# A change to a kernel

A Trainium2 kernel in Tile. Each change is traced through the code before it is run; then its result is given, and at the end why.

## The inputs

From the reference program:

~~~python
D_MODEL = 1024
BATCH = 1
SEQ = 512
DEPTH = 1
HGRN_HEADS = 8
HGRN_DK = 128
HGRN_DV = D_MODEL // HGRN_HEADS
HGRN_KEY_WIDTH = HGRN_HEADS * HGRN_DK
HGRN_WIDTH = HGRN_HEADS * HGRN_DV
HGRN_CHUNK = 64
HYENA_WIDTH = D_MODEL
HYENA_SHORT = 3
HYENA_BANDS = 16
HYENA_EMB = 1 + 2 * HYENA_BANDS
HYENA_FILTER_HIDDEN = 64
HYENA_MIN_DECAY = -math.log(1e-2) / 1.5
HYENA_MAX_DECAY = -math.log(1e-2) / 0.3
PEER_HEADS = 8
PEER_NKEYS = 128
PEER_EXPERTS = PEER_NKEYS * PEER_NKEYS
PEER_QDIM = 256
PEER_TOPK = 16
PEER_TOKEN_BLOCK = 128
N_BRANCHES = 2
IN_SPLITS = (HGRN_KEY_WIDTH, 2 * HGRN_KEY_WIDTH, 3 * HGRN_KEY_WIDTH,
             3 * HGRN_KEY_WIDTH + HGRN_WIDTH, 3 * HGRN_KEY_WIDTH + 2 * HGRN_WIDTH,
             3 * HGRN_KEY_WIDTH + 2 * HGRN_WIDTH + 3 * HYENA_WIDTH)
IN_COLS = 3 * HGRN_KEY_WIDTH + 2 * HGRN_WIDTH + 3 * HYENA_WIDTH + N_BRANCHES * D_MODEL
RMS_EPS = 1e-6
kernel_name = "hgrn2_hyena_peer_hybrid_block"
~~~

The reference program's inputs, by name, type and shape:

~~~text
x: float32 [1, 512, 1024]
norm_mix_g: float32 [1, 1024]
w_in: float32 [1, 1024, 10240]
hgrn_lb_logits: float32 [2, 1024]
hgrn_norm_g: float32 [1, 128]
hyena_conv_w: float32 [1, 3, 3072]
hyena_conv_b: float32 [1, 3072]
filt_w1: float32 [1, 33, 64]
filt_b1: float32 [1, 64]
filt_freq1: float32 [1, 64]
filt_w2: float32 [1, 64, 64]
filt_b2: float32 [1, 64]
filt_freq2: float32 [1, 64]
filt_w3: float32 [1, 64, 2048]
filt_decay: float32 [1, 2048]
hyena_bias: float32 [1, 1024]
w_branch_a: float32 [1, 1024, 1024]
w_branch_b: float32 [1, 1024, 1024]
w_out: float32 [1, 1024, 1024]
norm_ffn_g: float32 [1, 1024]
peer_w_q: float32 [1, 1024, 2048]
peer_subkeys: float32 [1, 8, 2, 128, 128]
peer_u: float32 [1, 16384, 1024]
peer_v: float32 [1, 16384, 1024]
norm_final_g: float32 [1024]
~~~

## The kernel

This version passes the check below. Parts that the changes do not touch are left out, as marked.

~~~python
import math
from contextlib import ExitStack
from itertools import chain, islice
import numpy as np
import concourse.bass as bass
import concourse.tile as tile
from concourse import mybir
F32 = mybir.dt.float32
F32R = mybir.dt.float32r
I32 = mybir.dt.int32
U32 = mybir.dt.uint32
U8 = mybir.dt.uint8
BF16 = mybir.dt.bfloat16
AF = mybir.ActivationFunctionType
ALU = mybir.AluOpType
AX = mybir.AxisListType
PSUM = bass.MemoryType.PSUM
DRAM = bass.MemoryType.DRAM
P = 128
L = 512
D = 1024
KB = D // P
TB = L // P
HEADS = 8
NK = 128
TOPK = 16
EPS = 1e-6
LEVELS = (128, 64, 32, 16, 8, 4, 2)
PAIRS = [(a, b) for a in range(TOPK) for b in range(TOPK) if (a + 1) * (b + 1) <= TOPK]
NPAIR = len(PAIRS)
NEG = -3.0e38
VEC = {}
# ... lines 33 to 38 left out
NVEC = _o
_c2 = (np.array([2 * math.pi - 6.28125], np.float32).view(np.uint32) & np.uint32(0xFFFFF000)).view(np.float32)[0]
TWO_PI = (6.28125, float(_c2), float(2 * math.pi - 6.28125 - float(_c2)))
PI_IN = float(np.float32(3.1415925))
class Ctx:
    pass
def weave(main, fill, per):
    spent = 0.0
    for c in main:
        spent += c or 0.0
        while spent >= per:
            spent -= per
            next(fill, None)
    for _ in fill:
        pass
def mixed(main, fill, n):
    for i, c in enumerate(main):
        yield c
        if i % n == n - 1:
            yield next(fill, 0.0)
    yield from fill
def advance(gen, cost):
    while cost > 0:
        cost -= next(gen, cost)
def run(gen):
    for _ in gen:
        pass
def split(nc, hi, lo, src, eng=None):
    nc.scalar.copy(hi, src)
    return (eng or nc.vector).tensor_sub(lo, src, hi).ins
def mm3(nc, out, terms, stop=True, late=0):
    n = len(terms)
    for i, ((ah, al), (bh, bl)) in enumerate(terms):
        nc.tensor.matmul(out, ah, bh, start=(i == 0), stop=False)
        nc.tensor.matmul(out, *((al, bh) if late else (ah, bl)), start=False, stop=False)
    for i, ((ah, al), (bh, bl)) in enumerate(terms):
        nc.tensor.matmul(out, *((ah, bl) if late else (al, bh)), start=False, stop=(stop and i == n - 1))
def vcol(C, name, i=0, n=1):
    o, w = VEC[name]
    return C.vec[:, o + i : o + i + n]
def log_table(C, after=None):
    if after is None:
        return C.nc.scalar.preload_act_table_set("natural_log_exp_and_others").ins
    with C.tc.issue_after(after):
        return C.nc.scalar.preload_act_table_set("natural_log_exp_and_others").ins
def rstd_from(C, out, ms, scale):
    C.nc.scalar.activation(out, ms, AF.Ln, scale=scale, bias=C.eps)
    C.nc.scalar.activation(out, out, AF.Exp, scale=-0.5)
def fetch_w(C, src):
    raw = C.wraw.tile([P, KB, P], F32, name="wraw")
    C.nc.sync.dma_start(raw, src)
    return raw
def load_w(C, src, raw=None, eng=None):
    nc = C.nc
    if raw is None:
        raw = fetch_w(C, src)
    hi = C.whi.tile([P, KB, P], F32R, name="whi")
    lo = C.whi.tile([P, KB, P], F32R, name="wlo")
    split(nc, hi, lo, raw, eng)
    return hi, lo
def proj(C, src, xh, xl, eng=None):
    hi, lo = load_w(C, src, eng=eng)
    ps = C.ps_mm.tile([P, L], F32, name="ps_mm")
    mm3(C.nc, ps, [((hi[:, k], lo[:, k]), (xh[:, k], xl[:, k])) for k in range(KB)])
    return ps
def proj_halves(C, srcs, xh, xl, between=None, raws=(None, None)):
    made = []
    for src, raw in zip(srcs, raws):
        hi, lo = load_w(C, src, raw)
        made.append((hi, lo, C.ps_mm.tile([P, L], F32, name="ps_mm")))
    for half in range(2):
        ts_ = slice(half * L // 2, (half + 1) * L // 2)
        for hi, lo, ps in made:
            mm3(C.nc, ps[:, ts_], [((hi[:, k], lo[:, k]), (xh[:, k, ts_], xl[:, k, ts_])) for k in range(KB)])
        if half == 0 and between:
            between()
    return [ps for _, _, ps in made]
def block_kernel(tc, a):
    nc = tc.nc
    with ExitStack() as ctx:
        const = ctx.enter_context(tc.tile_pool(name="const", bufs=1))
        ident = const.tile([P, P], F32, name="ident")
        ones = const.tile([P, P], F32, name="ones")
        nc.vector.memset(ones, 1.0)
        vec = const.tile([P, NVEC], F32, name="vec")
        nc.scalar.dma_start(ident, a["ident"])
        epsc = const.tile([P, 1], F32, name="epsc")
        nc.vector.memset(epsc, EPS)
        C = Ctx()
        C.fetch_vec = lambda: nc.scalar.dma_start(vec, a["vec"])
        C.nc, C.tc, C.a, C.ident, C.ones, C.vec, C.eps = nc, tc, a, ident, ones, vec, epsc
        C.outer = ctx
        dp = ctx.enter_context(tc.tile_pool(name="dram", bufs=1, space=DRAM))
        C.Gd = dp.tile([12, P, P * 32], F32, name="Gd")
        C.hd = dp.tile([L, D], F32, name="hd")
        C.kept = dp.tile([KEPT, P, 2, ND], F32, name="kept")
# ... lines 135 to 137 left out
def turn(C, xn, xh, xl, tb):
    nc = C.nc
    ts_ = slice(tb * P, tb * P + P)
    for half in range(2):
        pt = C.ps_x.tile([P, 512], F32, name="ps_x")
        for j in range(4):
            k = half * 4 + j
            nc.tensor.transpose(pt[:, j * P : j * P + P], xn[:, k * P : k * P + P], C.ident)
        ks = slice(half * 4, half * 4 + 4)
        src = pt.rearrange("p (j t) -> p j t", j=4)
        C.turned = nc.scalar.copy(xh[:, ks, ts_], src).ins
        nc.vector.tensor_sub(xl[:, ks, ts_], src, xh[:, ks, ts_])
FIRST_CONV = (8, 16)
def mixer(C):
    nc, tc, a = C.nc, C.tc, C.a
    wctx = C.wctx = ExitStack()
    C.wraw = wctx.enter_context(tc.tile_pool(name="wraw", bufs=3))
    C.whi = wctx.enter_context(tc.tile_pool(name="whi", bufs=2))
    C.ps_mm = wctx.enter_context(tc.tile_pool(name="ps_mm", bufs=3, space=PSUM))
    C.xctx = ExitStack()
    C.ps_x = C.xctx.enter_context(tc.tile_pool(name="ps_x", bufs=5, space=PSUM))
    xctx = ExitStack()
    xp = xctx.enter_context(tc.tile_pool(name="xp", bufs=1))
    xh = xp.tile([P, KB, L], F32R, name="xh")
    xl = xp.tile([P, KB, L], F32R, name="xl")
    with tc.tile_pool(name="norm", bufs=1) as n1, tc.tile_pool(name="norm2", bufs=TB) as n2:
        log_table(C)
        C.fetch_vec()
        gm = n1.tile([1, D], F32, name="gm")
        gps = [C.ps_x.tile([P, 512], F32, name="ps_x") for _ in range(2)]
        xns, raws = [], []
        for tb in range(TB):
            xn = n2.tile([P, D], F32, name="xn")
            nc.sync.dma_start(xn, a["x"][tb * P : tb * P + P])
            xns.append(xn)
            if tb == 0:
                nc.scalar.dma_start(gm, a["g_mix"])
                for c, pg in enumerate(gps):
                    nc.tensor.matmul(pg, C.ones[0:1], gm[:, c * 512 : c * 512 + 512], start=True, stop=True)
            elif tb < 3:
                raws.append(fetch_w(C, a["w_in"][40 + FIRST_CONV[tb - 1]]))
        for tb, xn in enumerate(xns):
            rs = token_rstd(C, n2, xn, "nrs")
            for c, pg in enumerate(gps):
                xc = xn[:, c * 512 : c * 512 + 512]
                nc.vector.scalar_tensor_tensor(xc, xc, rs, pg, op0=ALU.mult, op1=ALU.mult)
            turn(C, xn, xh, xl, tb)
    rctx = ExitStack()
    branch = rctx.enter_context(tc.tile_pool(name="branch", bufs=1, side="right"))
    C.yb = mg = branch.tile([P, KB, L], F32, name="yb")
    gctx = ExitStack()
    gbp = gctx.enter_context(tc.tile_pool(name="gates_b", bufs=1, side="right"))
    gts = [gbp.tile([P, L], F32, name=f"gt{db}") for db in range(4)]
    def gates_b():
        for db in range(KB):
            ps = proj(C, a["w_in"][72 + db], xh, xl)
            nc.scalar.activation(gts[db], ps, AF.Sigmoid)
            yield
    fill = gates_b()
    with ExitStack() as c2:
        hyena(C, c2, xh, xl, raws, fill)
    with tc.tile_pool(name="gb", bufs=1) as cp:
        gts += [cp.tile([P, L], F32, name=f"gt{db}") for db in range(4, KB)]
        next(fill)
        yh = cp.tile([P, KB, L], F32R, name="yh")
        yl = cp.tile([P, KB, L], F32R, name="yl")
# ... lines 204 to 210 left out
    ap = rctx.enter_context(tc.tile_pool(name="branch_a", bufs=1, side="right"))
    ya = ap.tile([P, KB, L], F32, name="ya")
    ga = ap.tile([P, KB, L], F32, name="ga")
    with ExitStack() as c2:
        rest = hgrn(C, c2, xh, xl, ya, ga)
    with tc.tile_pool(name="yah", bufs=1, side="right") as yp:
        yh = yp.tile([P, KB, L], F32R, name="yah")
        yl = yp.tile([P, KB, L], F32R, name="yal")
        for k in range(KB):
            split(nc, yh[:, k], yl[:, k], ya[:, k])
        run(rest)
        log_table(C, nc.scalar.activation(ga, ga, AF.Sigmoid).ins)
        xctx.close()
        C.woctx = ExitStack()
        wo = C.wo = C.woctx.enter_context(tc.tile_pool(name="wo", bufs=1))
        mh = wo.tile([P, KB, L], F32R, name="mgh")
        ml = wo.tile([P, KB, L], F32R, name="mgl")
        C.wos = []
        w2 = C.woctx.enter_context(tc.tile_pool(name="gwa", bufs=2))
        for db in range(KB):
            ps = proj(C, a["w_a"][db], yh, yl)
            t = w2.tile([P, L], F32, name="gt")
# ... lines 233 to 239 left out
def load_wo(C, pool, c):
    nc = C.nc
    if c % 2 == 0:
        C.wos.append((pool.tile([P, KB, 2 * P], F32R, name=f"woh{c}"), pool.tile([P, KB, 2 * P], F32R, name=f"wol{c}")))
    hi, lo = C.wos[c // 2]
    o = (c % 2) * P
    raw = C.wraw.tile([P, KB, P], F32, name="wraw")
    nc.sync.dma_start(raw, C.a["w_o"][c])
    split(nc, hi[:, :, o : o + P], lo[:, :, o : o + P], raw)
def reverse(ap):
    step, n = ap.ap[1]
    return bass.AP(ap.tensor, ap.offset + step * (n - 1), [ap.ap[0], [-step, n]])
def hyena(C, ctx, xh, xl, raws, fill):
    nc, tc, a = C.nc, C.tc, C.a
    cp = ctx.enter_context(tc.tile_pool(name="hyc", bufs=1))
    w2 = ctx.enter_context(tc.tile_pool(name="hyw", bufs=2))
    HC = 256
    FH = 64
    NJ = HC // P
    H = L // 2
    LOW = 32
    def one_row(name):
        t = cp.tile([P, HC], F32R, name=name)
        nc.vector.memset(t.bitcast(F32), 0.0)
        return t
    def split_row(t, src):
        nc.scalar.copy(t[0:1], src)
        nc.vector.tensor_sub(t[LOW : LOW + 1], src, t[0:1])
    first = dict(zip(FIRST_CONV, proj_halves(C, (None, None), xh, xl, raws=raws)))
    def conv(dst, blk):
        ps = first.pop(blk, None) or proj(C, a["w_in"][40 + blk], xh, xl)
        nc.scalar.activation(dst, ps, AF.Identity, scale=vcol(C, "cw1", blk), bias=vcol(C, "cb", blk))
        nc.vector.scalar_tensor_tensor(dst[:, 1:], ps[:, : L - 1], vcol(C, "cw0", blk), dst[:, 1:], op0=ALU.mult, op1=ALU.add)
        nc.vector.scalar_tensor_tensor(dst[:, : L - 1], ps[:, 1:], vcol(C, "cw2", blk), dst[:, : L - 1], op0=ALU.mult, op1=ALU.add)
    dft = {}
    hid2 = cp.tile([2 * FH, L], F32R, name="hid2")
    alt = cp.tile([P, H + 2], F32R, name="alt")
    altc = cp.tile([P, 1], F32R, name="altc")
    def setup(once):
        for name, w in (("ce", H + 2), ("so", H), ("co", H), ("se", H), ("coT", H), ("soT", H + 2)):
            hi = cp.tile([P, 2, w], F32R, name=name + "h")
            lo = cp.tile([P, 2, w], F32R, name=name + "l")
            for t in range(2):
                raw = once.tile([P, L], F32, name="dftraw", tag="ow", bufs=3)[:, :w]
# ... lines 284 to 286 left out
        raw = once.tile([P, L], F32, name="dftraw", tag="ow", bufs=3)
# ... lines 288 to 293 left out
        zT = w2.tile([P, L], F32, name="zT", tag="x1")[:33]
        nc.sync.dma_start(zT, a["zT"])
        fw1 = once.tile([33, FH], F32, name="fw1")
        nc.sync.dma_start(fw1, a["f_w1"])
        fw2 = once.tile([FH, FH], F32, name="fw2")
        nc.sync.dma_start(fw2, a["f_w2"])
        def sine_layer(dst, ps, b, q):
            arg = once.tile([P, L], F32, name="arg", tag="ow", bufs=3)[:FH]
            kf = once.tile([P, L], F32, name="kf", tag="ow", bufs=3)[:FH]
            nc.vector.tensor_scalar(arg, ps, vcol(C, b)[:FH], vcol(C, q)[:FH], op0=ALU.add, op1=ALU.mult)
            MAGIC = 1.5 * 2.0**23
            nc.vector.tensor_scalar(kf, arg, 1.0 / (2 * math.pi), MAGIC, op0=ALU.mult, op1=ALU.add)
            nc.vector.tensor_scalar(kf, kf, -MAGIC, None, op0=ALU.add)
            for c in TWO_PI:
                nc.vector.scalar_tensor_tensor(arg, kf, -c, arg, op0=ALU.mult, op1=ALU.add)
            nc.vector.tensor_scalar(arg, arg, PI_IN, -PI_IN, op0=ALU.min, op1=ALU.max)
            nc.scalar.activation(dst, arg, AF.Sin)
        hid1 = w2.tile([P, L], F32, name="hid1", tag="vv")[:FH]
        ps = C.ps_x.tile([P, L], F32, name="ps_x")
        nc.tensor.matmul(ps[:FH], fw1, zT, start=True, stop=True)
        sine_layer(hid1, ps[:FH], "f_b1", "f_q1")
        ps = C.ps_x.tile([P, L], F32, name="ps_x")
        nc.tensor.matmul(ps[:FH], fw2, hid1, start=True, stop=True)
        hid = w2.tile([P, L], F32, name="hid", tag="vv")[:FH]
# ... lines 318 to 320 left out
    def ft(dst, mat, fb, src, mid=None):
        mh, ml = dft[mat]
        sl = slice(fb * P, fb * P + P)
        mm3(nc, dst, [((mh[:, t, sl], ml[:, t, sl]), (src[0][:, t], src[1][:, t])) for t in range(2)], stop=mid is None, late=1)
        if mid is not None:
            nc.tensor.matmul(dst, alt[:, sl], mid, start=False, stop=True)
    def nyquist(dst, src, mid):
        for t in range(2):
            nc.tensor.matmul(dst, altc, src[0][:, t], start=(t == 0), stop=False)
            nc.tensor.matmul(dst, altc, src[1][:, t], start=False, stop=False)
        nc.tensor.matmul(dst, alt[:, 0:1], mid, start=False, stop=True)
    def psum(w=HC):
        return C.ps_x.tile([P, L], F32, name="ps_x")[:, :w]
    def hl(pool, shape, name, **kw):
        tag = kw.pop("tag", name)
        return (pool.tile(shape, F32R, name=name + "h", tag=tag + "h", **kw),
                pool.tile(shape, F32R, name=name + "l", tag=tag + "l", **kw))
    um, YN = one_row("um"), one_row("YN")
    mid = [one_row(f"fm{q}") for q in range(2)]
    for half in range(D // HC):
        x0 = cp.tile([P, NJ, L], F32, name="x0")
        u = cp.tile([P, NJ, L], F32, name="u")
        us = hl(cp, [P, 2, HC], "us")
        ud = hl(cp, [P, 2, HC], "ud")
        for j in range(NJ):
            cb = half * NJ + j
            x1 = w2.tile([P, L], F32, name="x1")
            vv = w2.tile([P, L], F32, name="vv")
# ... lines 349 to 352 left out
            sd = w2.tile([P, 2, H], F32, name="sd", bufs=1)
# ... lines 354 to 361 left out
            js = slice(j * P, j * P + P)
            for q, dst in enumerate((us, ud)):
                split(nc, dst[0][:, :, js], dst[1][:, :, js], pt[:, q * HC : q * HC + HC].rearrange("p (t c) -> p t c", t=2))
            pm = psum(P)
# ... lines 366 to 368 left out
        if half == 0:
            with tc.tile_pool(name="hyo", bufs=1, side="right") as once:
                setup(once)
        fw3 = w2.tile([2 * FH, 2, HC], F32, name="fw3", bufs=1)
# ... lines 373 to 375 left out
        fw3h = w2.tile([2 * FH, 2, HC], F32R, name="fw3h", bufs=1)
        fw3l = w2.tile([2 * FH, 2, HC], F32R, name="fw3l", bufs=1)
# ... lines 378 to 380 left out
        decb = w2.tile([P, 2, HC], F32, name="decb", bufs=1)
        with tc.issue_after(C.turned):
            for dr in range(2):
                o = dr * D + half * HC
                nc.scalar.dma_start(decb[:, dr], a["f_decay"][:, o : o + HC].to_broadcast([P, HC]))
            nc.scalar.activation(decb, decb, AF.Abs)
        pm_ = w2.tile([P, 2, 4, HC], F32, name="pm", bufs=1)
        for t in range(TB):
            win = w2.tile([P, 2, HC], F32, name="win")
# ... lines 390 to 402 left out
        for q in range(2):
            fh, fl = hl(cp, [P, 4, HC], f"f{q}")
            for o, op in ((0, ALU.add), (2, ALU.subtract)):
                t_ = w2.tile([P, 2, HC], F32, name="fold", tag="win")
                nc.vector.tensor_tensor(t_, pm_[:, q, 0:2], pm_[:, q, 2:4], op=op)
                split(nc, fh[:, o : o + 2], fl[:, o : o + 2], t_)
                fold.append((fh[:, o : o + 2], fl[:, o : o + 2]))
        ps_, pd_, ms_, md_ = fold
        kA, kB = [], []
        for fb in range(4):
            odd, b = fb // 2, fb % 2
            ps = psum()
            ft(ps, "co" if odd else "ce", b, pd_ if odd else ps_, None if odd else mid[0])
            k_ = cp.tile([P, HC], F32, name=f"kA{fb}")
            if fb == 0:
                nc.scalar.activation(k_, ps, AF.Identity, scale=vcol(C, "kscale"))
            else:
                nc.scalar.mul(k_, ps, 2.0 / 1024)
            kA.append(k_)
            ps = psum()
            ft(ps, "so" if odd else "se", b, ms_ if odd else md_, mid[1] if odd else None)
            k_ = cp.tile([P, HC], F32, name=f"kB{fb}")
            nc.scalar.mul(k_, ps, 2.0 / 1024)
            kB.append(k_)
        kN = w2.tile([1, HC], F32, name="kN", bufs=1)
        ps = psum()
# ... lines 429 to 432 left out
        for fb in range(4):
            odd, b = fb // 2, fb % 2
            ru = psum()
            ft(ru, "co" if odd else "ce", b, ud if odd else us, None if odd else um)
            su = psum()
            ft(su, "so" if odd else "se", b, us if odd else ud, um if odd else None)
            t1 = w2.tile([P, HC], F32, name="t1")
            t2 = w2.tile([P, HC], F32, name="t2")
# ... lines 441 to 444 left out
            t3 = w2.tile([P, HC], F32, name="t3", tag="t1")
            t4 = w2.tile([P, HC], F32, name="t4", tag="t2")
# ... lines 447 to 453 left out
        yn = w2.tile([1, HC], F32, name="yn", bufs=1)
        nc.vector.tensor_mul(yn, un[:1], kN)
        split_row(YN, yn)
        for j in range(NJ):
# ... lines 458 to 461 left out
            for b in range(2):
                for Y, fb, mat in ((Yr, b, "ce"), (Yi, 2 + b, "soT")):
                    terms.append(((Y[0][:, fb, cs], Y[1][:, fb, cs]), (dft[mat][0][:, b], dft[mat][1][:, b])))
            mm3(nc, pe, terms, stop=False)
            nc.tensor.matmul(pe, YN[:, cs], alt, start=False, stop=True)
            po = psum(H)
            terms = []
            for b in range(2):
                for Y, fb, mat in ((Yr, 2 + b, "coT"), (Yi, b, "se")):
                    terms.append(((Y[0][:, fb, cs], Y[1][:, fb, cs]), (dft[mat][0][:, b], dft[mat][1][:, b])))
            mm3(nc, po, terms)
            y = w2.tile([P, L], F32, name="yconv")
            ya_ = w2.tile([P, H], F32, name="yodd")
# ... lines 475 to 480 left out
def hgrn(C, ctx, xh, xl, ya, ga):
    nc, tc, a = C.nc, C.tc, C.a
    cp = ctx.enter_context(tc.tile_pool(name="hgc", bufs=1))
    lb = cp.tile([P, HEADS], F32, name="lb")
    omlb = cp.tile([P, HEADS], F32, name="omlb")
    lbs = cp.tile([P, HEADS], F32, name="lbs")
    mx = cp.tile([P, HEADS], F32, name="lbmx")
    e0 = cp.tile([P, 2, HEADS], F32, name="lbe")
# ... lines 489 to 497 left out
    masks = cp.tile([P, len(LEVELS), P], U8, name="masks")
    with tc.tile_pool(name="mskf", bufs=1) as mp:
        mf = mp.tile([P, len(LEVELS), P], F32, name="mf")
        nc.scalar.dma_start(mf, a["masks"])
        nc.vector.tensor_copy(masks, mf)
    smask = cp.tile([P, L], F32, name="smask")
    nc.scalar.dma_start(smask, a["smask"])
    w1 = ctx.enter_context(tc.tile_pool(name="hgw1", bufs=1))
    w2 = ctx.enter_context(tc.tile_pool(name="hgw", bufs=2))
    def ap(t, off, dims):
        base = t[:]
        return bass.AP(base.tensor, base.offset + off, [base.ap[0]] + dims)
    st = {}
    def project(hd):
        raw = w2.tile([P, 4, L], F32, name="raw")
        for j, blk in enumerate((8 + hd, 16 + hd, hd, 32 + hd)):
            ps = proj(C, a["w_in"][blk], xh, xl)
            nc.scalar.copy(raw[:, j], ps)
            yield
        st[hd] = [raw]
    def values(hd):
        ps = proj(C, a["w_in"][24 + hd], xh, xl)
        vT = w1.tile([P, L], F32, name="vT")
        nc.scalar.copy(vT, ps)
        st[hd].append(vT)
    def transposed(hd):
        vT = st[hd].pop()
        pt = C.ps_x.tile([P, L], F32, name="ps_x")
        for t in range(TB):
            nc.tensor.transpose(pt[:, t * P : t * P + P], vT[:, t * P : t * P + P], C.ident)
        vh = w2.tile([P, TB, P], F32, name="vh")
        nc.scalar.copy(vh, pt.rearrange("p (t c) -> p t c", t=TB))
        st[hd].insert(1, vh)
    def gates():
        for db in range(KB):
            ps = proj(C, a["w_in"][64 + db], xh, xl)
            nc.scalar.copy(ga[:, db], ps)
            yield
    def sigmoids(hd):
        raw = st[hd][0]
        KQ = w2.tile([P, 3, L], F32, name="KQ")
        sg = w1.tile([P, 2, L], F32, name="sg")
        so = w2.tile([P, 2, L], F32, name="so")
        lf = w1.tile([P, 2, L + 1], F32, name="lf")
# ... lines 542 to 550 left out
    def scores(hd):
        raw, vh, KQ, so, lf = st[hd]
        Z = w1.tile([P, 2, L], F32, name="Z")
        nc.vector.tensor_tensor_scan(Z[:, 0], smask, lf[:, 0, 1:], 0.0, op0=ALU.mult, op1=ALU.add)
        nc.vector.tensor_tensor_scan(Z[:, 1], lf[:, 1, :L], smask, 0.0, op0=ALU.add, op1=ALU.mult)
        sct = w2.tile([P, 4, P], F32, name="sct")
        ksum = w1.tile([P, L], F32, name="ksum")
        nc.vector.tensor_add(ksum, KQ[:, 0], KQ[:, 2])
        pd = C.ps_x.tile([P, L], F32, name="ps_x")
# ... lines 560 to 562 left out
        nc.scalar.copy(sct, pd.rearrange("p (c t) -> p c t", c=4))
        yield 2.0
        tot = w1.tile([P, 2, 4], F32, name="tot")
        nc.vector.tensor_copy(tot[:, 0], Z[:, 0, P - 1 :: P])
        nc.vector.tensor_add(tot[:, 1], Z[:, 1, P - 1 :: P], lf[:, 1, P::P])
        edec = w1.tile([P, 2, 4], F32, name="edec")
        nc.scalar.activation(edec, tot, AF.Exp)
        EZ = w1.tile([P, 2, L], F32, name="EZ")
        E0 = w1.tile([P, 2, L], F32, name="E0")
        nc.vector.tensor_tensor(EZ.rearrange("p d (c i) -> p d c i", i=P), tot[:, :, :, None].to_broadcast([P, 2, 4, P]),
                                Z.rearrange("p d (c i) -> p d c i", i=P), op=ALU.subtract)
        nc.scalar.activation(EZ, EZ, AF.Exp)
        nc.scalar.activation(E0, Z, AF.Exp)
        nc.vector.tensor_mul(EZ, KQ[:, 0:2], EZ)
        nc.vector.tensor_mul(E0, KQ[:, 1:3], E0)
        yield 4.0
        S = w1.tile([P, 2, 3, P], F32, name="S")
        for dr in range(2):
            src = EZ[:, 0] if dr == 0 else E0[:, 1]
            pt = C.ps_x.tile([P, L], F32, name="ps_x")
            for j in range(3):
                c = j + dr
                nc.tensor.transpose(pt[:, j * P : j * P + P], src[:, c * P : c * P + P], C.ident)
            KT = w1.tile([P, 3, P], F32, name=f"KT{dr}")
            nc.scalar.copy(KT, pt[:, : 3 * P].rearrange("p (j k) -> p j k", j=3))
            pst = C.ps_x.tile([P, L], F32, name="ps_x")
            for j in range(3):
                c = j + dr
                nc.tensor.matmul(pst[:, j * P : j * P + P], KT[:, j], vh[:, c], start=True, stop=True)
            p3 = pst.rearrange("p (j k) -> p j k", k=P)
            order = (0, 1, 2) if dr == 0 else (2, 1, 0)
            prev = None
            for j in order:
                c = j + dr
                if prev is None:
                    nc.vector.tensor_copy(S[:, dr, j], p3[:, j])
                else:
                    nc.vector.scalar_tensor_tensor(S[:, dr, j], S[:, dr, prev], edec[:, dr, c : c + 1], p3[:, j],
                                                   op0=ALU.mult, op1=ALU.add)
                prev = j
            yield 1.4 * dr
        for li, m in enumerate(LEVELS):
            hm, nb = m // 2, L // m
            Dt = w2.tile([P, 2, L], F32, name="Dt")
            KM = w2.tile([P, 2, L], F32, name="KM")
            h5 = lambda t: t.rearrange("p d (n s i) -> p d n s i", s=2, i=hm)
            ref = ap(Z, hm - 1, [[L + 1, 2], [m, nb], [0, hm]])
            z5, d5, k5 = h5(Z), h5(Dt), h5(KM)
            q5 = KQ.rearrange("p d (n s i) -> p d n s i", s=2, i=hm)
# ... lines 612 to 617 left out
            pl = C.ps_x.tile([P, L], F32, name="ps_x")
# ... lines 619 to 621 left out
            nc.vector.copy_predicated(sct, masks[:, li : li + 1, :].to_broadcast([P, 4, P]),
                                      pl.rearrange("p (c t) -> p c t", c=4))
            yield 3.1
        st[hd] += [sct, S, EZ, E0]
        if hd < HEADS - 1:
            st[hd].append(e.ins)
    def outputs(hd):
        raw, vh, KQ, so, lf, sct, S, EZ, E0 = st[hd]
        po = C.ps_x.tile([P, L], F32, name="ps_x")
# ... lines 631 to 637 left out
        o2 = w1.tile([P, L], F32, name="o2")
        nc.scalar.activation(o2, po, AF.Square)
        st[hd] += [po, o2]
    def normed(hd):
        so, po, o2 = st[hd][3], st[hd][-2], st[hd][-1]
        pm = C.ps_x.tile([P, L], F32, name="ps_x")
        nc.tensor.matmul(pm, C.ones, o2, start=True, stop=True)
        rs = w1.tile([P, L], F32, name="hrs")
        rstd_from(C, rs, pm, 1.0 / P)
        nc.vector.tensor_mul(rs, po, rs)
        nc.vector.scalar_tensor_tensor(ya[:, hd], rs, vcol(C, "hg"), so[:, 1], op0=ALU.mult, op1=ALU.mult)
    def beside(hd, work):
        for i, c in enumerate(work):
            if i == 0 and hd:
                normed(hd - 1)
            yield c
    gate = gates()
    run(project(0))
    sigmoids(0)
    values(0)
    transposed(0)
    for hd in range(HEADS):
        last = hd == HEADS - 1
        weave(scores(hd), beside(hd, islice(gate, KB - 3) if last else project(hd + 1)), 5.2 if last else 6.0)
        if not last:
            with tc.issue_after(st[hd].pop()):
# ... lines 664 to 666 left out
        if not last:
            transposed(hd + 1)
    next(gate)
    normed(HEADS - 1)
    return gate
def token_rstd(C, pool, src, name):
    nc = C.nc
    junk = pool.tile([P, D], F32, name="junk", bufs=1)
    ms = pool.tile([P, 1], F32, name=name)
    nc.scalar.activation(junk, src, AF.Square, accum_out=ms)
    rstd_from(C, ms, ms, 1.0 / D)
    return ms
GTB = 0
DTB = (1, 2, 3)
ND = len(DTB) * P
T0 = DTB[0] * P
RING = 14
KEPT = 19
LEFT = 4
UB = 2
MIX = 3
STEPS = 3.6
BEHIND = 3
LAG = 4
GQ = 32
NG = ND // GQ
WEIGHT = 2.25
END = 8
CHOICE = 0.39
BATCH = 0.15
LAST = 3
GR = 4
AHEAD = 3
GBUFS = 6
GAHEAD = 4
def peer(C, ctx, mh, ml):
    nc, tc, a = C.nc, C.tc, C.a
    cp = ctx.enter_context(tc.tile_pool(name="prc", bufs=1, side="right"))
    xh = cp.tile([P, KB, L], F32R, name="pxh")
    xl = cp.tile([P, KB, L], F32R, name="pxl")
    xg = cp.tile([P, D], F32, name="xg")
    gate = cp.tile([P, TB, P], F32, name="gate")
    eid = cp.tile([P, TB, P], F32, name="eid")
    v16 = cp.tile([P, TB, 16, TOPK], F32, name="v16")
    i16 = cp.tile([P, TB, 16, TOPK], U32, name="i16")
    pio = cp.tile([P, NPAIR, TOPK // 2], BF16, name="pio")
    with tc.tile_pool(name="pid", bufs=1) as ip:
        pid = ip.tile([P, NPAIR], F32, name="pid")
        nc.scalar.dma_start(pid, a["pair"].to_broadcast([P, NPAIR]))
        nc.vector.tensor_copy(pio, pid[:, :, None].to_broadcast([P, NPAIR, TOPK // 2]))
    iota = cp.tile([P, P, 4], BF16, name="iota")
    nc.gpsimd.iota(iota, pattern=[[1, P], [0, 4]], base=0, channel_multiplier=0, allow_small_or_imprecise_dtypes=True)
    gidx = cp.tile([P, P], I32, name="gidx")
    gdot = cp.tile([P, P], F32, name="gdot")
    gw = cp.tile([P, P], F32, name="gw")
    def chosen(pool, tb, part, ahead=2):
        return select(C, pool, tb, part, v16, i16, gate, eid, pio, ahead)
    projected(C, mh, ml, xh, xl, xg)
    rowctx = ExitStack()
    ring = rowctx.enter_context(tc.tile_pool(name="ring", bufs=RING // 2 + 1, side="right"))
    puctx = ExitStack()
    sgctx = ExitStack()
    pu = puctx.enter_context(tc.tile_pool(name="pu", bufs=UB, side="right"))
    s0 = sgctx.enter_context(tc.tile_pool(name="sg", bufs=1, side="right")).tile([P, 16, P], F32, name="s0")
# ... lines 731 to 733 left out
    def split_u(r):
        raw = pu.tile([P, KB, P], F32, name="uraw", bufs=3)
        nc.sync.dma_start(raw, a["uT"][r])
        uh = pu.tile([P, KB, P], F32R, name="uh")
        ul = pu.tile([P, KB, P], F32R, name="ul")
        ins = split(nc, uh, ul, raw, nc.gpsimd if looping else None)
        if looping:
            anchor[0] = ins
        factors[r] = uh, ul
    def act_row():
        r = order.pop(0)
        if r not in factors:
            split_u(r)
        if order:
            split_u(order[0])
        uh, ul = factors.pop(r)
        pa = C.ps_row.tile([P, 512], F32, name="ps_a")
        mm3(nc, pa[:, :ND], [((uh[:, k], ul[:, k]), (xh[:, k, T0 : T0 + ND], xl[:, k, T0 : T0 + ND])) for k in range(KB)])
        if r % 2 == 0:
            acts[r // 2] = ring.tile([P, 2, ND], F32, name="gact")
        g = acts[r // 2]
        last_gelu[0] = nc.scalar.activation(g[:, r % 2], pa[:, :ND], AF.Gelu_apprx_tanh).ins
        if r % 2 and r // 2 in kept:
            nc.scalar.dma_start(C.kept[kept.index(r // 2)], acts.pop(r // 2))
    NP = NK // 2
    kept = [p for p in range(NP) if (p + 1) * KEPT // NP > p * KEPT // NP]
    order = [r for r in range(NK) if r // 2 in kept] + [r for r in range(NK) if r // 2 not in kept]
    def act_rows():
        for _ in range(2 * KEPT + RING - LEFT):
            act_row()
            yield
    fill = act_rows()
    C.xctx.close()
    C.ps_row = ctx.enter_context(tc.tile_pool(name="ps_a", bufs=2, space=PSUM, side="right"))
    with tc.tile_pool(name="ps_s", bufs=3, space=PSUM) as C.ps_s:
        queries(C, xh, xl, v16, i16, s0, chosen, fill)
    C.wctx.close()
    with tc.tile_pool(name="gb", bufs=1) as gb, tc.tile_pool(name="slw", bufs=2) as sw, \
            tc.tile_pool(name="go", bufs=3) as go, tc.tile_pool(name="ps_g", bufs=5, space=PSUM) as ps_g:
        def best(pool):
            for hp in range(16):
                top16(C, pool, v16[:, GTB, hp], i16[:, GTB, hp], s0[:, hp])
                if hp % 2:
                    yield 0.2
            for c in chosen(pool, GTB, 0):
                yield 0.15 * c
        def main():
            rest = [(CHOICE * c for c in chosen(sw, tb, 1)) for tb in DTB]
            yield from rest[0]
            for k, tb in enumerate(DTB):
                nxt = rest[k + 1] if k + 1 < len(DTB) else best(sw)
                yield from mixed(gates_out(C, gb, go, ps_g, k, tb, gate, eid, iota), nxt, MIX if tb != DTB[-1] else 2)
        weave(main(), fill, 1.0)
    sgctx.close()
    pg = rowctx.enter_context(tc.tile_pool(name="pg", bufs=2))
    pv = rowctx.enter_context(tc.tile_pool(name="pv", bufs=AHEAD + 1))
    swctx = ExitStack()
    sw = swctx.enter_context(tc.tile_pool(name="slw2", bufs=1))
    ps_o = ctx.enter_context(tc.tile_pool(name="ps_o", bufs=1, space=PSUM))
    acc = [[ps_o.tile([P, 512], F32, name=f"acc{t}{c}") for c in range(2)] for t in range(len(DTB))]
    gacc = xg
    def gather(gp, tab, j):
        t = gp.tile([P, D], F32, name="grow")
        with tc.issue_after(anchor[0]):
            nc.gpsimd.indirect_dma_start(out=t, out_offset=None, in_=tab,
                                         in_offset=bass.IndirectOffsetOnAxis(ap=gidx[:, j : j + 1], axis=0))
        return t
    def gathered():
        yield from chosen(sw, GTB, 1, 1)
        nc.vector.tensor_copy(gidx, eid[:, GTB])
        swctx.close()
        gp = rowctx.enter_context(tc.tile_pool(name="gp", bufs=GBUFS))
        asked = chain(((a["u"], j) for j in range(P)), ((a["v"], j) for j in range(P)))
        there = [gather(gp, *q) for q in islice(asked, GAHEAD)]
        def row():
            there.extend(gather(gp, *q) for q in islice(asked, 1))
            return there.pop(0)
        for j in range(P):
            t = row()
            nc.vector.scalar_tensor_tensor(t, t, 1.0, xg, op0=ALU.mult, op1=ALU.mult, accum_out=gdot[:, j : j + 1])
            yield 1.2
        nc.scalar.activation(gw, gdot, AF.Gelu_apprx_tanh)
        nc.vector.tensor_mul(gw, gw, gate[:, GTB])
        for j in range(P):
            t = row()
            if j == 0:
                nc.vector.tensor_scalar(gacc, t, gw[:, 0:1], None, op0=ALU.mult)
            else:
                nc.vector.scalar_tensor_tensor(gacc, t, gw[:, j : j + 1], gacc, op0=ALU.mult, op1=ALU.add)
            yield 1.2
    prep = {}
    def split_v(r):
        vl = pv.tile([P, D], F32R, name="vl")
        vh = pv.tile([P, D], F32R, name="vh")
        raw = pv.tile([P, D], F32, name="vraw", bufs=3)
        nc.sync.dma_start(raw, a["v"][r * P : r * P + P])
        split(nc, vh, vl, raw)
        prep[r] = vh, vl
    def gated(p):
        r = 2 * p
        if r % GR == 0:
            gt = pg.tile([P, NG, GR * GQ], F32, name="gt")
            nc.sync.dma_start(gt, C.Gd[:, :, r * GQ : (r + GR) * GQ].rearrange("g p x -> p g x"))
            prep["gt"] = gt.rearrange("p g (r t) -> p r g t", t=GQ)
        if p in kept:
            g = pg.tile([P, 2, ND], F32, name="gkept", bufs=1)
            nc.sync.dma_start(g, C.kept[kept.index(p)])
        else:
            g = acts.pop(p)
        g4 = g.rearrange("p r (g t) -> p r g t", t=GQ)
        nc.vector.tensor_mul(g4, g4, prep["gt"][:, r % GR : r % GR + 2])
        gh = pg.tile([P, 2, ND], F32R, name="gh", bufs=3)
        gl = pg.tile([P, 2, ND], F32R, name="gl", bufs=3)
        split(nc, gh, gl, g)
        prep["g", p] = gh, gl
    def combine(r, ks=range(len(DTB)), cs=range(2)):
        vh, vl = prep[r]
        gh, gl = (t[:, r % 2] for t in prep["g", r // 2])
        for k in ks:
            ts_ = slice(k * P, k * P + P)
            for c in cs:
                ds_ = slice(c * 512, c * 512 + 512)
                nc.tensor.matmul(acc[k][c], gh[:, ts_], vh[:, ds_], start=(r == 0), stop=False)
                nc.tensor.matmul(acc[k][c], gh[:, ts_], vl[:, ds_], start=False, stop=False)
                nc.tensor.matmul(acc[k][c], gl[:, ts_], vh[:, ds_], start=False, stop=(r == NK - 1))
    def rows():
        for r in range(AHEAD - 1):
            split_v(r)
        for _ in range(LEFT - 1):
            act_row()
            yield 3.5
        gated(0)
        act_row()
        split_v(AHEAD - 1)
        gated(1)
        yield 3.5
        n = len(order)
        for r in range(NK):
            while order and (n - len(order)) * (NK - END) < (r + 1) * n:
                act_row()
                if not order:
                    log_table(C, last_gelu[0])
                    puctx.close()
                    fetch_residual()
            if r + AHEAD < NK:
                split_v(r + AHEAD)
            if r % 2 == 0 and r // 2 + 2 < NP:
                gated(r // 2 + 2)
            if r < NK - LAST:
                combine(r)
            elif r == NK - 1:
                for k in range(len(DTB)):
                    for c in range(2):
                        for q in range(NK - LAST, NK):
                            combine(q, (k,), (c,))
            yield WEIGHT
    fin = {}
    def fetch_residual():
        fin["pool"] = fp = rowctx.enter_context(tc.tile_pool(name="fin", bufs=1, side="right"))
        fin["g"] = gf = fp.tile([P, D], F32, name="gf")
        nc.scalar.dma_start(gf, a["g_fin"].to_broadcast([P, D]))
        for tb in range(TB):
            fin[tb] = fp.tile([P, D], F32, name=f"ht{tb}")
            nc.scalar.dma_start(fin[tb], C.hd[tb * P : tb * P + P])
    looping.append(True)
    weave(rows(), gathered(), 1.0)
    fp = fin["pool"]
    rss = {}
    def summed(tb):
        ht = fin[tb]
        junk = fp.tile([P, D], F32, name="junk")
        ms = fp.tile([P, 2], F32, name=f"ms{tb}")
        for c in range(2):
            ds_ = slice(c * 512, c * 512 + 512)
            nc.vector.tensor_add(ht[:, ds_], ht[:, ds_], gacc[:, ds_] if tb == GTB else acc[DTB.index(tb)][c])
            nc.scalar.activation(junk[:, ds_], ht[:, ds_], AF.Square, accum_out=ms[:, c : c + 1])
        rs = rss[tb] = fp.tile([P, 1], F32, name=f"rs{tb}")
        nc.vector.tensor_add(rs, ms[:, 0:1], ms[:, 1:2])
        rstd_from(C, rs, rs, 1.0 / D)
    def scaled(tb):
        for c in range(2):
            ds_ = slice(c * 512, c * 512 + 512)
            nc.vector.scalar_tensor_tensor(fin[tb][:, ds_], fin[tb][:, ds_], rss[tb], fin["g"][:, ds_], op0=ALU.mult, op1=ALU.mult)
            (nc.sync, nc.scalar)[c].dma_start(a["out"][tb * P : tb * P + P, ds_], fin[tb][:, ds_])
    summed(GTB)
    scaled(GTB)
    for k, tb in enumerate(DTB):
        summed(tb)
        if k:
            scaled(DTB[k - 1])
    scaled(DTB[-1])
    rowctx.close()
def projected(C, mh, ml, xh, xl, xg):
    nc, tc, a = C.nc, C.tc, C.a
    with tc.tile_pool(name="wo4", bufs=1) as w4, tc.tile_pool(name="wo2", bufs=2) as wo2:
        load_wo(C, w4, 6)
        load_wo(C, w4, 7)
        gfn = w4.tile([P, D], F32, name="gfn")
        nc.scalar.dma_start(gfn, a["g_ffn"].to_broadcast([P, D]))
        xns = []
        for tb in range(TB):
            h = wo2.tile([P, D], F32, name="h")
            nc.scalar.dma_start(h, a["x"][tb * P : tb * P + P])
            ts_ = slice(tb * P, tb * P + P)
            for c, (hi, lo) in enumerate(C.wos):
                ps = C.ps_mm.tile([P, L], F32, name="ps_mm")
# ... lines 940 to 943 left out
            xn = xg if tb == GTB else wo2.tile([P, D], F32, name="xn")
            nc.vector.scalar_tensor_tensor(xn, h, rs, gfn, op0=ALU.mult, op1=ALU.mult)
            xns.append(xn)
            if tb:
                turn(C, xns[tb - 1], xh, xl, tb - 1)
        C.first = proj_halves(C, [a["w_q"][hp] for hp in range(2)], xh, xl, lambda: turn(C, xns[TB - 1], xh, xl, TB - 1))
    C.woctx.close()
def queries(C, xh, xl, v16, i16, s0, chosen, fill):
    nc, tc, a = C.nc, C.tc, C.a
    with tc.tile_pool(name="slc", bufs=1) as cp, tc.tile_pool(name="slw0", bufs=2) as w2, tc.tile_pool(name="slw1", bufs=2) as sw:
        sk = cp.tile([P, 16, P], F32, name="sk")
        nc.scalar.dma_start(sk, a["skT"])
        def scores(hp, ps):
            qT = w2.tile([P, L], F32, name="qT")
            nc.scalar.copy(qT, ps)
            pt = C.ps_s.tile([P, 512], F32, name="ps_s")
            for tb in range(TB):
                nc.tensor.matmul(pt[:, tb * P : tb * P + P], qT[:, tb * P : tb * P + P], sk[:, hp], start=True, stop=True)
            pt = pt.rearrange("p (t n) -> p t n", t=TB)
            s = w2.tile([P, len(DTB), P], F32, name="s")
            nc.scalar.copy(s, pt[:, DTB[0] : DTB[-1] + 1])
            nc.scalar.copy(s0[:, hp], pt[:, GTB])
            for k, tb in enumerate(DTB):
                top16(C, w2, v16[:, tb, hp], i16[:, tb, hp], s[:, k])
        early = chain(*(chosen(sw, tb, 0) for tb in DTB))
        for hp in range(16):
            scores(hp, C.first[hp] if hp < 2 else proj(C, a["w_q"][hp], xh, xl))
            if hp >= HEADS - 1:
                advance(early, STEPS)
                next(fill)
        for _ in range(BEHIND):
            advance(early, STEPS)
            next(fill)
        run(early)
def pair_groups(lo, hi, o=0):
    out = []
    for aa in range(TOPK):
        b0, nb = lo // (aa + 1), hi // (aa + 1) - lo // (aa + 1)
        if out and out[-1][2:4] == [b0, nb]:
            out[-1][1] += 1
        elif nb:
            out.append([aa, 1, b0, nb, o])
        o += nb
    return out, o
FIRST, NFIRST = pair_groups(0, TOPK // 2)
OTHERS, _ = pair_groups(TOPK // 2, TOPK, NFIRST)
PAIR_ID = [PAIRS.index((x, y)) for g in (FIRST, OTHERS) for a0, na, b0, nb, _ in g
           for x in range(a0, a0 + na) for y in range(b0, b0 + nb)]
def select(C, w2, tb, part, v16, i16, gate, eid, pio, ahead=2):
    nc = C.nc
    H = HEADS // 2
    hs = slice(part * 2 * H, part * 2 * H + 2 * H)
    ks = slice(part * H * TOPK, part * H * TOPK + H * TOPK)
    i16f = w2.tile([P, 2 * H, TOPK], F32, name="i16f")
    nc.vector.tensor_copy(i16f, i16[:, tb, hs])
    ctop = w2.tile([P, H, TOPK], F32, name="ctop")
    cpos = w2.tile([P, H, TOPK], U32, name="cpos")
    cs = w2.tile([P, H, NPAIR], F32, name="cs")
    ci = w2.tile([P, H, NPAIR], F32, name="ci")
    i1x = w2.tile([P, H, TOPK], F32, name="i1x")
# ... lines 1004 to 1006 left out
    for dst, x1, x2, groups in ((cs, vv[:, :, 0], vv[:, :, 1], pair_groups(0, TOPK)[0]), (ci, i1x, ii[:, :, 1], FIRST + OTHERS)):
        for a0, na, b0, nb, off in groups:
            nc.vector.tensor_tensor(
                dst[:, :, off : off + na * nb].rearrange("p h (a b) -> p h a b", b=nb),
                x1[:, :, a0 : a0 + na, None].to_broadcast([P, H, na, nb]),
                x2[:, :, None, b0 : b0 + nb].to_broadcast([P, H, na, nb]), op=ALU.add)
    yield 2.0
    for hd in range(H):
        top16(C, w2, ctop[:, hd], cpos[:, hd], cs[:, hd])
    yield 2.5
    ex = w2.tile([P, H, TOPK], F32, name="ex")
    sm = w2.tile([P, H], F32, name="sm")
    mx = w2.tile([P, H], F32, name="mx")
    nc.vector.tensor_reduce(mx, ctop, axis=AX.X, op=ALU.max)
    nc.vector.tensor_tensor(ex, ctop, mx[:, :, None].to_broadcast([P, H, TOPK]), op=ALU.subtract)
    cpf = w2.tile([P, H, TOPK], BF16, name="cpf")
    nc.vector.tensor_copy(cpf, cpos)
    yield 1.0
    found = []
    def reduce():
        out, terms = found.pop(0)
        nc.vector.reduce_sum(out, terms, axis=AX.X)
    H2, K2 = 2, TOPK // 2
    for hd in range(0, H, H2):
        for k0, n in ((0, NFIRST), (K2, NPAIR)):
            one = w2.tile([P, H2, NPAIR, K2], BF16, name="one", bufs=2)
            terms = w2.tile([P, H2, K2, NPAIR], F32, name="exp", bufs=ahead + 1)
            nc.vector.tensor_tensor(one[:, :, :n], pio[:, None, :n].to_broadcast([P, H2, n, K2]),
                                    cpf[:, hd : hd + H2, None, k0 : k0 + K2].to_broadcast([P, H2, n, K2]), op=ALU.is_equal)
            nc.vector.tensor_mul(terms[:, :, :, :n], one[:, :, :n].rearrange("p h j k -> p h k j"),
                                 ci[:, hd : hd + H2, None, :n].to_broadcast([P, H2, K2, n]))
            out = eid[:, tb, ks].rearrange("p (h k) -> p h k", k=TOPK)[:, hd : hd + H2, k0 : k0 + K2]
            found.append((out, terms[:, :, :, :n]))
            if len(found) > ahead:
                reduce()
            yield 0.7 if k0 == 0 else 1.3
        if hd == 0:
            nc.scalar.activation(ex, ex, AF.Exp)
    nc.vector.reduce_sum(sm, ex, axis=AX.X)
    nc.vector.reciprocal(sm, sm)
    nc.vector.tensor_tensor(gate[:, tb, ks].rearrange("p (h k) -> p h k", k=TOPK), ex,
                            sm[:, :, None].to_broadcast([P, H, TOPK]), op=ALU.mult)
    while found:
        reduce()
def gates_out(C, gb, go, ps_g, k, tb, gate, eid, iota):
    nc = C.nc
    i1 = gb.tile([P, P], F32, name="i1")
    i2 = gb.tile([P, P], F32, name="i2")
    ii = gb.tile([P, P], I32, name="ii")
    nc.vector.tensor_copy(ii, eid[:, tb])
    nc.vector.tensor_scalar(ii, ii, 127, None, op0=ALU.bitwise_and)
    nc.vector.tensor_copy(i2, ii)
    nc.vector.tensor_sub(i1, eid[:, tb], i2)
    nc.vector.tensor_scalar(i1, i1, 1.0 / 128, None, op0=ALU.mult)
    tr = gb.tile([P, P // 4, 2, 4], BF16, name="tr", bufs=2)
    tg = gb.tile([P, P], F32, name="tg", bufs=2)
    pt = ps_g.tile([P, 512], F32, name="ps_g")
    for j, src in enumerate((i1, i2, gate[:, tb])):
        nc.tensor.transpose(pt[:, j * P : j * P + P], src, C.ident)
    nc.scalar.copy(tr.rearrange("p b j t -> p j b t"), pt[:, : 2 * P].rearrange("p (j b t) -> p j b t", j=2, t=4))
    nc.scalar.copy(tg, pt[:, 2 * P : 3 * P])
    NB = P // 4
    made, prods = {}, {}
    for b in range(NB + LAG + 1):
        if b < NB:
            one = go.tile([P, 2, P, 4], BF16, name="one", bufs=3)
            rows = go.tile([P, 4, P], F32, name="rows", bufs=LAG + 2)
            own = go.tile([P, 4, P], F32, name="own", bufs=LAG + 2)
            nc.vector.tensor_tensor(one, iota[:, None].to_broadcast([P, 2, P, 4]),
                                    tr[:, b, :, None, :].to_broadcast([P, 2, P, 4]), op=ALU.is_equal)
            nc.scalar.copy(rows, one[:, 0].rearrange("p i t -> p t i"))
            nc.vector.tensor_tensor(own, one[:, 1].rearrange("p i t -> p t i"),
                                    tg[:, b * 4 : b * 4 + 4, None].to_broadcast([P, 4, P]), op=ALU.mult)
            made[b] = rows, own
        if LAG <= b < NB + LAG:
            rows, own = made.pop(b - LAG)
            pg = prods[b - LAG] = ps_g.tile([P, 512], F32, name="ps_g")
            for q in range(4):
                nc.tensor.matmul(pg[:, q * P : q * P + P], own[:, q], rows[:, q], start=True, stop=True)
        if b > LAG:
            g, t0 = divmod((b - LAG - 1) * 4, GQ)
            if t0 == 0:
                Gs = gb.tile([P, P, GQ], F32, name="Gs", bufs=2)
            nc.scalar.copy(Gs[:, :, t0 : t0 + 4], prods.pop(b - LAG - 1).rearrange("p (t i) -> p i t", t=4))
            if t0 + 4 == GQ:
                nc.sync.dma_start(C.Gd[k * (P // GQ) + g], Gs.rearrange("p i t -> p (i t)"))
        yield BATCH
def top16(C, pool, val, idx, src):
    nc = C.nc
    rest = pool.tile(list(src.shape), F32, name="rest", tag=f"rest{src.shape[-1]}")
    nc.vector.max(val[:, 0:8], src)
    nc.vector.max_index(idx[:, 0:8], val[:, 0:8], src)
    nc.vector.match_replace(rest, val[:, 0:8], src, NEG)
    nc.vector.max(val[:, 8:16], rest)
    nc.vector.max_index(idx[:, 8:16], val[:, 8:16], rest)
def constants():
    H = L // 2
    n = np.arange(H)
    def trig(f, k, t):
        return f(2 * np.pi * ((k[None, :] * t[:, None]) % (2 * L)) / (2 * L))
# ... lines 1107 to 1135 left out
def layout(inputs):
    A = {k: np.asarray(v) for k, v in inputs.items()}
# ... lines 1138 to 1161 left out
    def put(name, v):
        o, wd = VEC[name]
        v = v.reshape(-1)
        if v.shape[0] == 64:
            vec[:64, o] = v
        else:
            vec[:, o : o + wd] = v.reshape(wd, P).T
    out["g_mix"] = ca(A["norm_mix_g"])
# ... lines 1170 to 1186 left out
def kernel(**inputs):
    import concourse.bacc as bacc
    from concourse.bass_utils import run_bass_kernel_spmd
    arrays = layout(inputs)
    nc = bacc.Bacc("TRN2", target_bir_lowering=False, num_devices=1)
    args = {k: nc.dram_tensor("in_" + k, v.shape, mybir.dt.from_np(v.dtype), kind="ExternalInput").ap()
            for k, v in arrays.items()}
    args["out"] = nc.dram_tensor("out", (L, D), F32, kind="ExternalOutput").ap()
    with tile.TileContext(nc) as tc:
        block_kernel(tc, args)
    r = run_bass_kernel_spmd(nc, [{"in_" + k: v for k, v in arrays.items()}], core_ids=[0])
    return np.asarray(r.results[0]["out"]).reshape(1, L, D)
~~~

## The check

Each version is built for the chip and then run in the instruction-level simulator with its race detector on. The run must end, and the outputs must be finite and agree with the reference within bounds. A version can fail by a data race, a semaphore race, a deadlock, NaN or inf, wrong values, a read of memory that it has not written, or a refusal by the build. The simulator fills memory that was never written with NaN and refuses most reads of bytes that still belong to an earlier tile. Tile gives a tile its slot at its first write; tiles of one tag take their slots in the order in which the code first writes them, while other ready work may be reordered; a deadlock over slots is found when the kernel is built. The race detector takes semaphore waits and drains, with what follows from them, as order. Queue order serves between TensorE's matmuls and transposes, except in the row-tile case below; on another engine it does not order a compute instruction's write after an earlier compute instruction's read, whatever the distance. It also counts as data races, when nothing orders them, two engines on one PSUM bank and 32-partition quadrant, reads included; two matmuls from different row tiles of one tiling mode into one bank and quadrant; and two Pool instructions in which different Q7 cores both read or both write the same 16 partitions, the cores being counted from each operand's start partition. A wait on an engine's compute instruction covers its earlier compute instructions. Most reads of SBUF or PSUM bytes last written under another tensor's name are refused, padding included.

## Change 1, to the kernel above

~~~diff
--- before.py
+++ after.py
@@ -577,6 +577,7 @@
         nc.vector.tensor_mul(E0, KQ[:, 1:3], E0)
         yield 4.0
         S = w1.tile([P, 2, 3, P], F32, name="S")
+        KTs = []
         for dr in range(2):
             src = EZ[:, 0] if dr == 0 else E0[:, 1]
             pt = C.ps_x.tile([P, L], F32, name="ps_x")
@@ -585,6 +586,9 @@
                 nc.tensor.transpose(pt[:, j * P : j * P + P], src[:, c * P : c * P + P], C.ident)
             KT = w1.tile([P, 3, P], F32, name=f"KT{dr}")
             nc.scalar.copy(KT, pt[:, : 3 * P].rearrange("p (j k) -> p j k", j=3))
+            KTs.append(KT)
+        yield 2.0
+        for dr, KT in enumerate(KTs):
             pst = C.ps_x.tile([P, L], F32, name="ps_x")
             for j in range(3):
                 c = j + dr
@@ -600,7 +604,6 @@
                     nc.vector.scalar_tensor_tensor(S[:, dr, j], S[:, dr, prev], edec[:, dr, c : c + 1], p3[:, j],
                                                    op0=ALU.mult, op1=ALU.add)
                 prev = j
-            yield 1.4 * dr
         for li, m in enumerate(LEVELS):
             hm, nb = m // 2, L // m
             Dt = w2.tile([P, 2, L], F32, name="Dt")
@@ -681,16 +684,17 @@
 ND = len(DTB) * P
 T0 = DTB[0] * P
 RING = 14
-KEPT = 19
-LEFT = 4
+KEPT = 22
+LEFT = 6
 UB = 2
 MIX = 3
-STEPS = 3.6
-BEHIND = 3
+EARLY = 2
+STEPS = 3.0
+BEHIND = 2
 LAG = 4
 GQ = 32
 NG = ND // GQ
-WEIGHT = 2.25
+WEIGHT = 1.5
 END = 8
 CHOICE = 0.39
 BATCH = 0.15
@@ -774,15 +778,17 @@
             for hp in range(16):
                 top16(C, pool, v16[:, GTB, hp], i16[:, GTB, hp], s0[:, hp])
                 if hp % 2:
-                    yield 0.2
-            for c in chosen(pool, GTB, 0):
-                yield 0.15 * c
+                    yield 0.4
+        def weighed(tb, parts):
+            for part in parts:
+                for c in chosen(sw, tb, part):
+                    yield CHOICE * c
         def main():
-            rest = [(CHOICE * c for c in chosen(sw, tb, 1)) for tb in DTB]
+            rest = [weighed(tb, [part for part in range(2) if part or k >= EARLY]) for k, tb in enumerate(DTB)]
             yield from rest[0]
             for k, tb in enumerate(DTB):
                 nxt = rest[k + 1] if k + 1 < len(DTB) else best(sw)
-                yield from mixed(gates_out(C, gb, go, ps_g, k, tb, gate, eid, iota), nxt, MIX if tb != DTB[-1] else 2)
+                yield from mixed(gates_out(C, gb, go, ps_g, k, tb, gate, eid, iota), nxt, MIX)
         weave(main(), fill, 1.0)
     sgctx.close()
     pg = rowctx.enter_context(tc.tile_pool(name="pg", bufs=2))
@@ -799,12 +805,16 @@
                                          in_offset=bass.IndirectOffsetOnAxis(ap=gidx[:, j : j + 1], axis=0))
         return t
     def gathered():
-        yield from chosen(sw, GTB, 1, 1)
+        for part in range(2):
+            yield from chosen(sw, GTB, part, 1)
         nc.vector.tensor_copy(gidx, eid[:, GTB])
         swctx.close()
         gp = rowctx.enter_context(tc.tile_pool(name="gp", bufs=GBUFS))
         asked = chain(((a["u"], j) for j in range(P)), ((a["v"], j) for j in range(P)))
-        there = [gather(gp, *q) for q in islice(asked, GAHEAD)]
+        there = []
+        for q in islice(asked, GAHEAD):
+            there.append(gather(gp, *q))
+            yield 1.2
         def row():
             there.extend(gather(gp, *q) for q in islice(asked, 1))
             return there.pop(0)
@@ -861,16 +871,18 @@
             split_v(r)
         for _ in range(LEFT - 1):
             act_row()
-            yield 3.5
+            yield 5.0
         gated(0)
         act_row()
         split_v(AHEAD - 1)
         gated(1)
-        yield 3.5
+        yield 5.0
         n = len(order)
         for r in range(NK):
+            spent = WEIGHT
             while order and (n - len(order)) * (NK - END) < (r + 1) * n:
                 act_row()
+                spent += WEIGHT
                 if not order:
                     log_table(C, last_gelu[0])
                     puctx.close()
@@ -886,7 +898,7 @@
                     for c in range(2):
                         for q in range(NK - LAST, NK):
                             combine(q, (k,), (c,))
-            yield WEIGHT
+            yield spent
     fin = {}
     def fetch_residual():
         fin["pool"] = fp = rowctx.enter_context(tc.tile_pool(name="fin", bufs=1, side="right"))
@@ -965,7 +977,7 @@
             nc.scalar.copy(s0[:, hp], pt[:, GTB])
             for k, tb in enumerate(DTB):
                 top16(C, w2, v16[:, tb, hp], i16[:, tb, hp], s[:, k])
-        early = chain(*(chosen(sw, tb, 0) for tb in DTB))
+        early = chain(*(chosen(sw, tb, 0) for tb in DTB[:EARLY]))
         for hp in range(16):
             scores(hp, C.first[hp] if hp < 2 else proj(C, a["w_q"][hp], xh, xl))
             if hp >= HEADS - 1:
~~~

### Trace

1. The diff, in order.
 - `scores`: the loop over `dr` splits in two. Both `pt`/`KT` stages run first, then `yield 2.0`, then the `pst` matmuls and the `S` recurrence. `yield 1.4 * dr` goes. Touches `ps_x` (5 banks), `KT0`, `KT1`, `S`.
 - Constants: KEPT 22, LEFT 6, EARLY 2, STEPS 3.0, BEHIND 2, WEIGHT 1.5. Touches `C.kept`, `ring`, the row order and emission order.
 - `best`/`main`: the part 0 choice for GTB leaves `best`; `weighed` runs the parts; MIX is 3 throughout.
 - `gathered`: both parts for GTB in `slw2`; a yield after each initial gather.
 - `rows`: yields 5.0 and `spent`.
 - `queries`: `early` covers `DTB[:EARLY]`.

2. `scores`, split loop. Do `KT0` and `KT1` share a slot in `w1` with bufs=1? They are named `f"KT{dr}"`, so they have separate tags. `KTs` holds `KT0, KT1`, and `enumerate` returns dr 0, 1. `c = j + dr` is recomputed in the second loop, and `p3`, `order`, `prev` remain inside it. `KT[:, j]` is written by `nc.scalar.copy(KT, ...)` before the matmul. `S[:, 0]` and `S[:, 1]` are all written as before.

3. PSUM at the new yield. Each `pt` is last read by its copy, before the yield, so none stays needed across it. `project` takes `ps_mm`. Does `normed(hd-1)` move? In `weave` with 6.0: 2, 6 gives the first `next`; then old 0, 1.4, and level sums 4.5, 7.6, 4.7, 7.8, 4.9, 8.0, 5.1. New: 2.0, then 5.1, 8.2, 5.3, 8.4, 5.5, 8.6, 5.7. The fill runs at levels 2, 4, 6 in both. `normed` is emitted at the first `next`, ahead of the `KT` part. `po` of the previous head is therefore last read before `pst` is used.

4. Last head, 5.2. New: 2, 6→0.8, 2.8, 5.9→0.7, 3.8, 6.9→1.7, 4.8, 7.9→2.7, 5.8→0.6: five steps, exactly `islice(gate, KB - 3)`. `weave` drains anyway. `next(gate)` then takes the sixth and `rest` the last two, as before.

5. KEPT = 22. `kept` takes p where 22(p+1)//64 rises: p = 2 is first (66//64 = 1), p = 63 last, 22 in all. `C.kept` has KEPT = 22 entries, indices 0..21. `order` begins with 44 kept rows, then 84 others.

6. `act_rows` makes 2·22+14−6 = 52 rows: 44 kept and 8 others, four full pairs. `queries` takes 9+2 = 11, and `weave` drains the other 41. In `rows`, five more give 13 unkept rows, 7 pairs begun; `gated(0)` pops pair 0, complete. The sixth completes pair 6, then `gated(1)` pops pair 1. n = 128−58 = 70.

7. Can the ring, bufs = 14//2+1 = 8, deadlock? A kept pair leaves through its DMA to `C.kept`. Before the loop at most 7 unkept pairs are live. At r = 0 one row begins the eighth pair, with pairs 0 and 1 consumed: 6 live. r = 1: 14+ceil(1.17) = 16 rows, 8 pairs, two consumed: 6. r = 3: 17 rows, 9 pairs; pairs p ≤ 3 gated include three unkept: 6. Afterwards production is 70/240 = 0.292 pairs per r and consumption 42/128 = 0.328. The live count falls. No allocation waits on a later release.

8. Falling supply: can `acts.pop(p)` miss a key or take a half-written pair? At r = 2k, rows made are 14+ceil(70(2k+1)/120), and 2·N(k+3) are needed, N(m) = m−22m//64.
 - k = 0: 15 against 4.
 - k = 25: 14+30 = 44 against 2·(28−9) = 38.
 - k = 49: 72 against 70. k = 52: 76 against 74.
 - k = 55: 79 against 2·(58−19) = 78, the tightest.
 - k = 58: 83 against 82. k = 59: 84 against 82; all 84 are made by here.
 The while loop precedes `gated` in each trip, which closes it.

9. Kept pairs: `gated(2)` at r = 0 loads `C.kept[0]`, written by a DMA long before in program order, and `C.kept` is a Tile tile, so the dependency is tracked. `gkept` bufs=1 is last read by `split(nc, gh, gl, g)` in the same call. `gh` bufs=3 holds pairs r/2, r/2+1, r/2+2. With LAST = 3 the final pairs are 62 and 63. Fits.

10. `queries`: `early` starts after `scores(7)`; part 0 reads `hs` = 0:8, written by hp 0..7. Blocks 1 and 2 cost 9.5 each, 19 in all; eleven advances of 3.0 and `run(early)` finish them.

11. `main`: k = 0 and 1 give `[1]`, k = 2 gives `[0, 1]`. `weighed(3, [0, 1])` is the `nxt` of k = 1, and `mixed` ends with `yield from fill`, so gate and eid of block 3 are complete before `gates_out` k = 2. Does `sw` in `weighed` meet the later rebinding to `slw2`? `weave(main(), fill, 1.0)` consumes everything before that assignment. `best` still writes `v16`, `i16` for GTB from `s0` before `sgctx.close()`.

12. `gathered`: both parts precede `tensor_copy(gidx, eid[:, GTB])`; `eid` and `gate` live in `prc`. Does part 1 in a bufs=1 pool stall? All part 0 readers, the final `while found: reduce()` included, come earlier in the program. `exp` has ahead+1 = 2 slots: one pending when the next is taken, and a reduce after each append but the first. `slw2` has the same tags as before; no growth. `swctx.close()` follows both parts.

13. Gathers: `anchor[0]` is set by the first `act_row` after `looping.append(True)`, through `split_u(order[0])`, before `rows` first yields. No `issue_after` block spans the new yield. Live rows: GAHEAD 4 plus one, 5 of GBUFS 6. The Trainium skill (DMA page) says an indirect DMA is issued from GPSIMD, which holds.

14. Pool order: `gathered` needs 14 steps for the choices, so `gp` opens on about the fifteenth, in the third 5.0 yield. `fin` opens only when `order` empties near r = 119, after `puctx.close()`. `rowctx` unwinds in stack order. Total cost 30+192+105 = 327 steps against about 274 needed, and `weave` drains regardless. `gw` is computed near step 147, before `gacc = xg` is overwritten and after both gate parts.

15. The unseen parts of `select`, `scores`, `outputs` and `block_kernel` are partly left out; nothing in the changed lines depends on a name changed there. No new kind of engine operand appears: the added lines move or reorder existing instructions or, with KEPT 22, repeat the store and load for three more kept pairs, and Tile derives the waits.

16. Weighing: no fault was found. The riskiest new access is `acts.pop(p)` with the slower row supply, 79 rows against 78 at r = 110, closed by the while loop standing ahead of `gated`. Next is `weighed` with the rebound `sw`, closed by the draining `weave`. The forecast is a pass.

Verdict before the run: it passes the check (chance of passing: 88 in 100).

### Result

The version passed the check. It also gave the right result on a Trainium2 chip.

## Why change 1 passed

A near version read memory that it had not written, or went out of bounds:

~~~text
RuntimeError: Attempt to read data for sbuf tensor eid_6790 (id: 919) accessed memory that's potentially conflicting with
  - yb_202 (line 187, 
~~~

From that version to this one:

~~~diff
--- before.py
+++ after.py
@@ -780,7 +780,10 @@
                 if hp % 2:
                     yield 0.4
+        def weighed(tb, parts):
+            for part in parts:
+                for c in chosen(sw, tb, part):
+                    yield CHOICE * c
         def main():
-            rest = [(CHOICE * c for part in range(2) if part or k >= EARLY for c in chosen(sw, tb, part))
-                    for k, tb in enumerate(DTB)]
+            rest = [weighed(tb, [part for part in range(2) if part or k >= EARLY]) for k, tb in enumerate(DTB)]
             yield from rest[0]
             for k, tb in enumerate(DTB):
~~~

The place that could most easily have broken is when `k` and `tb` are bound in `main`. In the near version each element of `rest` is a lazy generator expression. Python evaluates only its first iterable, `range(2)`, at once. `k >= EARLY` and `chosen(sw, tb, part)` are evaluated on the first `next`, when the comprehension has ended with k = 2 and tb = 3. All three generators then choose for block 3. Part 1 of blocks 1 and 2, columns 64 to 127 of `eid[:, tb]`, is never written, since `early` makes only part 0 there. `nc.vector.tensor_copy(ii, eid[:, tb])` in `gates_out` is likely the refused read. The message names `eid` against the older tensor `yb`, but not the instruction.

In this version `weighed(tb, [part for part in range(2) if part or k >= EARLY])` passes `tb` and an already built list as arguments, so each generator keeps its own block: parts [1], [1], [0, 1] for blocks 1, 2, 3. The kernel before the change was safe because `chosen(sw, tb, 1)` was itself the first iterable, evaluated at once. The deciding rule is Python's, seen in the code; the checker's refusal of a read of bytes that still belong to an earlier tile turns it into the message.

The trace in hindsight. The forecast was right. Step 11 decided it: it got the part lists and blocks right and closed the rebinding of `sw`, but never asked when `k` and `tb` are bound, which is the near version's fault. Step 6 is false in "The sixth completes pair 6": kept pairs begin 2, 5, 8, so the unkept ones run 0, 1, 3, 4, 6, 7, 9, and the fourteenth unkept row completes pair 9. The counts of rows and slots built on it stand. Step 8's "79 against 2·(58−19) = 78, the tightest" is not so: its own 83 against 82 is as tight, and at k = 60 `gated(62)` needs 84 rows of the 84 made. The supply still holds, since all 84 are made by k = 59. The pass settles the doubts on ring slots, row supply and the longer chain in `slw2`. Step 15 sets aside left-out lines; step 3's end on `po` leans partly on `outputs`.

To carry over. When a change moves a call out of the first iterable of a generator expression built inside a comprehension, check when each loop variable is read, and whether every block's part of the tile is still written before its reader.
